# A change to a kernel

A Trainium2 kernel in raw Bass. Each change is traced through the code before it is run; then its result is given, and at the end why.

## The inputs

From the reference program:

~~~python
D_MODEL = 1024
BATCH = 1
SEQ = 1024
DEPTH = 1
DEC_BATCH = 8
DEC_SEQ = 8
PAST_LEN = 1024
PAGE_SIZE = 128
H_M = 4
DH_M = D_MODEL // 2 // H_M
W_M = H_M * DH_M
H_S = 8
DH_S = D_MODEL // 2 // H_S
W_S = H_S * DH_S
N_IN = 4 * W_M + 2 * H_M + 3 * W_S
MLSTM_CHUNK = 64
SB_QBLOCK = 128
SB_BIAS_INIT = -7.0
GATE_SOFTCAP = 15.0
PEER_HEADS = 8
PEER_NKEYS = 128
PEER_NEXPERTS = PEER_NKEYS * PEER_NKEYS
PEER_DKEY = 256
PEER_TOPK = 16
PEER_BLOCK = 128
EPS = 1e-6
kernel_name = 'hymba_mlstm_stickbreak_peer_step'
~~~

The reference program's inputs, by name, type and shape:

~~~text
x_prompt: float32 [1, 1024, 1024]
x_sample: float32 [8, 8, 1024]
cache_sb_k: float32 [1, 80, 128, 8, 64]
cache_sb_v: float32 [1, 80, 128, 8, 64]
state_mlstm_C: float32 [1, 8, 4, 128, 128]
state_mlstm_n: float32 [1, 8, 4, 128]
state_mlstm_m: float32 [1, 8, 4]
page_table: int32 [8, 8]
c_prompt: float32 [1, 1024]
c_sample: float32 [8, 1024]
w_ada: float32 [1, 1024, 6144]
b_ada: float32 [1, 6144]
norm_mix_g: float32 [1, 1024]
norm_ffn_g: float32 [1, 1024]
w_in: float32 [1, 1024, 3592]
b_gates: float32 [1, 8]
qnorm_g: float32 [1, 8, 64]
knorm_g: float32 [1, 8, 64]
sb_bias: float32 [1, 8]
mlstm_head_g: float32 [1, 4, 128]
w_out: float32 [1, 1024, 1024]
w_query: float32 [1, 1024, 2048]
sub_keys_a: float32 [1, 128, 128]
sub_keys_b: float32 [1, 128, 128]
expert_u: float32 [1, 16384, 1024]
expert_v: float32 [1, 16384, 1024]
~~~

## The kernel

This version passes the check below. Parts that the changes do not touch are left out, as marked.

~~~python
from contextlib import ExitStack
import numpy as np
import concourse.bass as bass
from concourse import mybir
ALU = mybir.AluOpType
ACT = mybir.ActivationFunctionType
AX = mybir.AxisListType
F32 = mybir.dt.float32
BF16 = mybir.dt.bfloat16
I32 = mybir.dt.int32
U32 = mybir.dt.uint32
ds = bass.ds
P = 128
D = 1024
KD = D // P
SEQ = 1024
NT = SEQ // P
NB = 8
SQ = 8
NS = NB * SQ
PAST = 1024
PAGE = 128
NPG = PAST // PAGE
HM, DM = 4, 128
HS, DS = 8, 64
WM, WS = HM * DM, HS * DS
NIN = 4 * WM + 2 * HM + 3 * WS
TT = SEQ + NS
CAP = 15.0
EPS = 1e-6
HIDE = -1e30
PH, NK, DK, TK = 8, 128, 128, 16
NE = NK * NK
KX = PH * TK
HT = 32
D0, D1 = 4, 8
TD = (D1 - D0) * P
GATHER_TILES = [0, 1, 2, 3, NT]
# ... lines 39 to 44 stand in the diff
FAR = float(2 * NE)
STEPS, SOFT_STEP = 2 * PH + 1 + PH + PH // 2 + 1, 2 * PH + PH
EXP_LN = "natural_log_exp_and_others"
class Signal:
    def __init__(self, sem, per=1, ahead=0):
        self.sem, self.per, self.ahead = sem, per, ahead
    def at(self, k, n=None):
# ... lines 52 to 54 left out
def build(nc, io):
    ctx = ExitStack()
    with ctx:
        scopes = [(ctx, [])]
        def sem(name):
            scope, held = scopes[-1]
            held.append(scope.enter_context(nc.semaphore(name)))
            return held[-1]
        def pool_dma_sem(name):
            return ctx.enter_context(nc.semaphore(name))
# ... lines 65 to 88 left out
        mod_d = dram("mod_d", (1 + NB, 6 * D))
        mix_d = dram("mix_d", ((NT + 1) * P, 4 * WM))
        sq_d = dram("sq_d", ((NT + 1) * P, WS))
        x1_d = dram("x1_d", ((NT + 1) * P, D))
        shared = dict(nc=nc, pool_dma_sem=pool_dma_sem, io=io, sem=sem, signal=signal, reached=reached, prime=prime,
                      mod_d=mod_d, mix_d=mix_d, sq_d=sq_d, x1_d=x1_d)
        outer = ExitStack()
        with outer:
# ... lines 97 to 103 left out
            with nc.sbuf_tensor("w_in_sb", [P, KD, NIN], F32) as w_in_sb:
# ... lines 105 to 107 left out
            with nc.sbuf_tensor("cols", [P, NT + 1, P], F32) as cols, \
                 nc.sbuf_tensor("bm_rows", [HM, TT], F32) as bm_rows, \
                 nc.sbuf_tensor("carry_all", [P, HM, NT + NB], F32) as carry_all, \
                 nc.sbuf_tensor("w_out_sb", [P, KD, D], F32) as w_out:
# ... lines 112 to 114 left out
                with nc.sbuf_tensor("hcat_s", [P, D], F32) as hcat_s, \
                     nc.sbuf_tensor("past_K", [P, 2, NPG, WS], F32) as Kp, \
                     nc.sbuf_tensor("past_V", [P, 2, NPG, WS], F32) as Vp, \
                     nc.sbuf_tensor("past_rows", [P, NB * NPG], I32) as rows:
                    shared.update(hcat_s=hcat_s, Kp=Kp, Vp=Vp, rows=rows, past_v_in=pool_dma_sem("past_v_in"),
                                  past_k_in=[pool_dma_sem(f"past_k_in{n}") for n in range(4)])
                    phase(sample_mlstm, **shared)
                    phase(sample_attention, **shared)
# ... lines 123 to 130 stand in the diff
    NC_, CH = 6 * D // 512, 512
    NBUF = 3
    with ExitStack() as ctx:
        sb = lambda n, s, d=F32: ctx.enter_context(nc.sbuf_tensor(n, s, d))
        ps = lambda n, s, d=F32: ctx.enter_context(nc.psum_tensor(n, s, d))
        R = 1 + NB
# ... lines 137 to 166 left out
        def _(pool):
# ... lines 168 to 171 left out
            for n in range(NC_):
                if n >= 2:
                    pool.wait_ge(mod_added, n - 1)
                bias = io["b_ada"][0:1, n * CH:(n + 1) * CH].broadcast_to([R, CH])
# ... lines 176 to 230 left out
def load_rows(eng, dst, mod_d, col, sample):
    if sample:
        src = mod_d[1:1 + NB, col:col + D].unsqueeze(1).broadcast_to([NB, SQ, D])
    else:
        src = mod_d[0:1, col:col + D].broadcast_to([P, D])
    return eng.dma_start(dst, src)
def projection(nc, io, sem, signal, reached, prime, mod_d, mix_d, sq_d, ident, w_in_sb, w_in_loaded, gate_rows, **_):
    with ExitStack() as ctx:
        sb = lambda n, s, d=F32: ctx.enter_context(nc.sbuf_tensor(n, s, d))
        ps = lambda n, s, d=F32: ctx.enter_context(nc.psum_tensor(n, s, d))
        x = sb("x", [P, D])
        gain, shift = sb("gain", [P, D]), sb("shift", [P, D])
# ... lines 243 to 249 left out
        ssq, ssh = sb("ssq", [P, 1]), sb("ssh", [P, 2, HS])
        rstd, rsh = sb("rstd", [P, 1]), sb("rsh", [P, 2, HS])
# ... lines 252 to 258 left out
        consts_in, mods_in = sem("consts_in"), sem("mods_in")
        x_in, x_free = signal("x_in", 16), signal("x_free", 1, 1)
# ... lines 261 to 264 left out
        gate_a, gate_v, gate_t, gate_c = signal("gate_a", 2), signal("gate_v", 3), signal("gate_t"), signal("gate_c")
# ... lines 266 to 283 left out
            def load(k, sample):
                reached(sp, x_free, x_free.ago(k))
                if sample:
                    load_rows(sp, gain[0:NS, :], mod_d, D, True).then_inc(mods_in, 16)
                    load_rows(sp, shift[0:NS, :], mod_d, 0, True).then_inc(mods_in, 16)
                    sp.wait_ge(mods_in, 64)
                    sp.dma_start(x[0:NS, :], io["x_sample"].rearrange("b q d -> (b q) d")).then_inc(x_in.sem, 16)
                else:
                    sp.dma_start(x[:, :], io["x_prompt"][0, ds(k * P, P), :]).then_inc(x_in.sem, 16)
# ... lines 293 to 452 left out
def gates(nc, io, sem, signal, reached, ident, gate_rows, cols, bm_rows, carry_all, sel_head, **_):
    NCH = NT + NB
    with ExitStack() as ctx:
        sb = lambda n, s, d=F32: ctx.enter_context(nc.sbuf_tensor(n, s, d))
        ps = lambda n, s, d=F32: ctx.enter_context(nc.psum_tensor(n, s, d))
# ... lines 458 to 548 left out
    SLOTS = NT * HS
    with ExitStack() as ctx:
        sb = lambda n, s, d=F32: ctx.enter_context(nc.sbuf_tensor(n, s, d))
        ps = lambda n, s, d=F32: ctx.enter_context(nc.psum_tensor(n, s, d))
        gate_a = sb("gate_a_rows", [P, D])
# ... lines 554 to 556 left out
        after = sb("after", [P, P])
# ... lines 558 to 568 left out
        den, ssq, fac = sb("den", [P, 2, HM]), sb("m_ssq", [P, HM]), sb("fac", [P, HM])
# ... lines 570 to 602 left out
            def load(k):
                if k >= 1:
                    sp.wait_ge(mix_free, k)
                    sp.wait_ge(up_out, k)
                sp.dma_start(mx[:, :, :], mix_d[k * P:(k + 1) * P, :].rearrange("p (j n) -> p j n", j=4)).then_inc(mix_in, 16)
                sp.dma_start(v1[:, :, 0:DM], mix_d[k * P:(k + 1) * P, 2 * WM:3 * WM].rearrange("p (h n) -> p h n", h=HM)).then_inc(mix_in, 16)
# ... lines 609 to 962 left out
    at = bass.IndirectOffsetOnAxis(rows[:, g * 2 * NPG + n:g * 2 * NPG + n + 1], 0)
# ... lines 964 to 967 left out
        sb = lambda n, s, d=F32: ctx.enter_context(nc.sbuf_tensor(n, s, d))
# ... lines 969 to 983 left out
        den, ssq, fac, junk = sb("s_den", [NS, 2, HM]), sb("s_ssq", [NS, HM]), sb("s_fac", [NS, HM]), sb("s_junk", [NS, P])
        table, table_f = sb("s_table", [P, NB * NPG], I32), sb("s_table_f", [P, NB * NPG])
        lane, lane_f = sb("s_lane", [P, 1], I32), sb("s_lane_f", [P, 1])
        table_in, lane_set, rows_set = sem("s_table_in"), sem("s_lane_set"), sem("s_rows_set")
        psQ, psN, psE = ps("s_psQ", [P, 2 * HM, NS]), ps("s_psN", [P, NBH]), ps("s_psE", [P, 512])
# ... lines 989 to 1015 left out
            def keep(a, pattern, base, cm, fill):
                pool.affine_select(out=a, in_=a, compare_op=ALU.is_ge, fill=fill, base=base, pattern=pattern, channel_multiplier=cm)
                pool.drain()
# ... lines 1019 to 1176 left out
        sb = lambda n, s, d=F32: ctx.enter_context(nc.sbuf_tensor(n, s, d))
        ps = lambda n, s, d=F32: ctx.enter_context(nc.psum_tensor(n, s, d))
        gate_a = sb("a_gate", [NS, D])
# ... lines 1180 to 1191 left out
        bias = sb("a_bias", [P, 1])
# ... lines 1193 to 1227 left out
            def keep(a, pattern, base, cm, op=ALU.is_ge, fill=0.0):
                pool.affine_select(out=a, in_=a, compare_op=op, fill=fill, base=base, pattern=pattern, channel_multiplier=cm)
                pool.drain()
# ... lines 1231 to 1458 left out
        sb = lambda n, s, d=F32, new=sb: new(f"{name}_{n}", s, d)
# ... lines 1460 to 1464 left out
        self.found, self.found_i = sb("found", [P, KX]), sb("found_i", [P, KX], I32)
        self.gates, self.gsum = sb("gates", [P, PH, TK]), sb("gsum", [P, PH])
# ... lines 1467 to 1469 left out
def choose(dve, c, scores, scores_in, soft_v, soft_a, nth):
# ... lines 1471 to 1518 left out
    dve.tensor_reduce(c.gsum[:, :], c.gates[:, :, :], AX.X, ALU.add)
    dve.drain()
    dve.reciprocal(c.gsum[:, :], c.gsum[:, :])
    dve.drain()
# ... lines 1523 to 1545 stand in the diff
        ps = lambda n, s, d=F32: ctx.enter_context(nc.psum_tensor(n, s, d))
        ident = sb("r_ident", [P, P])
        hT_g = sb("hT_g", [P, KD, P])
        w_q = sb("w_query_sb", [P, 2, KD, 512])
        sub, sub_rows = sb("sub_keys_T", [P, 2, NK]), sb("sub_keys", [P, 2, NK])
        gain, shift = sb("r_gain", [P, D]), sb("r_shift", [P, D])
        xp, hf = sb("r_x", [P, 2, D]), sb("hf", [P, D])
        qT = sb("qT", [P, 2, 4, P])
        sc, sg = sb("scores", [P, 2, 2 * PH, NK]), sb("scores_g", [P, 2 * PH, NK])
        c = Choice(sb, "r")
        number, number_i = sb("number", [P, NK]), sb("number_i", [P, NK], I32)
        ab = sb("ab", [P, 2, KX])
        ssq, rstd = sb("r_ssq", [P, 1]), sb("r_rstd", [P, 1])
# ... lines 1559 to 1591 stand in the diff
                    sp.wait_ge(q_out, n - 1)
                sp.dma_start(w_q[:, n % 2, :, :], io["w_query"][0, :, n % NG * 512:(n % NG + 1) * 512].rearrange("(k p) n -> p k n", p=P)).then_inc(wq_in[n % 2], 16)
            def keep(d, quarter):
                q = d * (P // HT) + quarter
                sp.wait_ge(g_kept, d * (P // GT) + (quarter + 1) * HT // GT)
                sp.dma_start(G_d[q], gs[:, q % NS_, :, :]).then_inc(g_stored[q % NS_], 16)
            load(0)
            for n, name in enumerate(("sub_keys_a", "sub_keys_b")):
                sp.dma_start(sub_rows[:, n, :], io[name][0]).then_inc(sub_in, 16)
# ... lines 1601 to 1631 stand in the diff
        def _(pool):
            pool.iota(number_i[:, :], [[1, NK]], base=0, channel_multiplier=0)
            pool.iota(c.far_i[:, :], [[1, NC]], base=0, channel_multiplier=0)
            pool.memset(ident[:, :], 0.0)
            pool.drain()
            pool.affine_select(out=ident[:, :], in_=ident[:, :], compare_op=ALU.not_equal, fill=1.0, base=0,
# ... lines 1638 to 1643 stand in the diff
            pe.wait_ge(set_up, 1)
            pe.transpose(psT[:, 0:NK], sub_rows[:, 0, :], ident[:, :])
            pe.transpose(psT[:, NK:2 * NK], sub_rows[:, 1, :], ident[:, :]).then_inc(sub_t, 1)
            pe.wait_ge(sub_c, 1)
            def turn(i):
                pe.wait_ge(h_d, i + 1)
# ... lines 1650 to 1655 left out
            def queries(i, k, g):
# ... lines 1657 to 1661 left out
                if n >= 1:
                    pe.wait_ge(q_copied, n)
# ... lines 1664 to 1668 left out
            def score(i, g):
                n = NG * i + g
                pe.wait_ge(q_copied, n + 1)
                if n >= 1:
                    pe.wait_ge(sc_copied, n)
                for u in range(4):
# ... lines 1675 to 1681 stand in the diff
                pe.transpose(psT[:, P:2 * P], ab[:, 1, :], ident[:, :])
                pe.transpose(psT[:, 2 * P:3 * P], c.gates[:, :, :].rearrange("p h k -> p (h k)"), ident[:, :]).then_inc(made_t, 1)
            def spread(i):
                pe.wait_ge(oa_set, i + 1)
                pe.wait_ge(ob_set, i + 1)
                if i >= 2:
                    pe.wait_ge(g_kept, i - 1)
                for t in range(GT):
# ... lines 1690 to 1719 stand in the diff
                    act.wait_ge(q_out, NG * (before(k) + 1))
                act.activation(turned(k, slice(0, 4)), psT[:, 0:512].rearrange("p (j t) -> p j t", t=P)[:, :, 0:rows(k)], ACT.Copy).then_inc(hT_a, 1)
            def copy_queries(i, g):
                n = NG * i + g
# ... lines 1724 to 1737 stand in the diff
                for t in range(GT):
                    m = act.activation(oa[:, i % NO, t, :], oa[:, i % NO, t, :], ACT.Copy, scale=kT[:, d % 2, 2, n * GT + t:n * GT + t + 1])
                m.then_inc(oa_set, 1)
            def keep(i):
                q, t0 = i * GT // HT, i * GT % HT
                act.wait_ge(g_out, i + 1)
# ... lines 1744 to 1761 stand in the diff
                        if 2 <= at < 2 + NG:
# ... lines 1763 to 1795 stand in the diff
                dve.wait_ge(h_t, i + 1)
                if not is_dense(k) and nth_kept[k] >= 1:
                    dve.wait_ge(q_out, NG * (before(k) + 1))
                dve.tensor_copy(turned(k, slice(4, 8)), psT[:, 512:1024].rearrange("p (j t) -> p j t", t=P)[:, :, 0:rows(k)]).then_inc(hT_v, 1)
            def keep_picks(d):
                dve.wait_ge(made_t, d + 1)
                dve.tensor_copy(kT[:, d % 2, :, :], psT[:, 0:3 * P].rearrange("p (j t) -> p j t", t=P)).then_inc(kT_set, 1)
                dve.drain()
            def hot(i, d, n):
# ... lines 1805 to 1813 stand in the diff
                dve.tensor_scalar(ab[:, 0, :], ab[:, 1, :], ROUND, -ROUND, ALU.add, ALU.add)
                dve.drain()
# ... lines 1816 to 1838 stand in the diff
                    next(pieces, None)
# ... lines 1840 to 1857 stand in the diff
    FOLD, RIPE, KEEP, LOAD = PB, 2 * PB, 3 * PB, 4 * PB
    with ExitStack() as ctx:
        sb = lambda n, s, d=F32: ctx.enter_context(nc.sbuf_tensor(n, s, d))
        ps = lambda n, s, d=F32: ctx.enter_context(nc.psum_tensor(n, s, d))
# ... lines 1862 to 1866 left out
        g = sb("e_g", [P, 2, TD // HT, GA, HT])
        W = sb("e_W", [P, NW, TD])
        gate, gate_s = sb("e_gate", [P, D]), sb("e_gate_s", [NS, D])
        x1 = sb("e_x1", [P, D])
# ... lines 1871 to 1877 stand in the diff
        set_up = sem("e_setup")
# ... lines 1879 to 1881 left out
        pu_in, pv_in = [pool_dma_sem(f"pick_u_in{i}") for i in range(NGU)], [pool_dma_sem(f"pick_v_in{i}") for i in range(NGV)]
        xg_in, xr_in, fold_in, y_kept = pool_dma_sem("x_rows_in"), pool_dma_sem("x1_rows_in"), pool_dma_sem("fold_in"), pool_dma_sem("y_rows_kept")
        dotted, acted, spent, y_set = sem("dotted"), sem("acted"), sem("spent"), sem("y_set")
        sc_in = pool_dma_sem("sc_in")
        soft_v, soft_a, made = sem("e_soft_v"), sem("e_soft_a"), sem("e_made")
        block = ctx.enter_context(nc.Block())
        u_rows = io["expert_u"][0].rearrange("(a b) d -> a b d", b=P)
        v_rows = io["expert_v"][0].rearrange("(a b) d -> a b d", b=P)
        half_cols = lambda half: slice(half * 512, (half + 1) * 512)
        fin_x = lambda k: u[:, k, :] if k < NU else uT[:, 0, :, :].rearrange("p c e -> p (c e)")
        pace = lambda q: (first[q] - first[q - 1]) // STEPS
# ... lines 1893 to 1899 stand in the diff
            load_rows(sp, gate_s[:, :], mod_d, 5 * D, True).then_inc(gate_in, 16)
            load_rows(sp, gate[:, :], mod_d, 5 * D, False).then_inc(gate_in, 16)
# ... lines 1902 to 1918 left out
            sp.wait_ge(u_turned, 2 * NK)
            sp.wait_ge(h_out, NK)
            for k in range(ND):
                sp.dma_start(fin_x(k), x1_d[(D0 + k) * P:(D0 + k + 1) * P, :]).then_inc(x1_in, 16)
            for k in range(ND):
                sp.wait_ge(f_done, k + 1)
                sp.dma_start(io["y_prompt"][0, (D0 + k) * P:(D0 + k + 1) * P, :], fin_x(k)).then_inc(f_kept, 16)
            sp.wait_ge(f_kept, 16 * ND)
        @block.gpsimd
# ... lines 1928 to 1934 stand in the diff
            pool.affine_select(out=ident[:, :], in_=ident[:, :], compare_op=ALU.not_equal, fill=1.0, base=0,
# ... lines 1936 to 1966 stand in the diff
                if q >= 1 and j == KEEP:
                    keep(q - 1)
                if j == LOAD:
                    load_x(q)
            def keep(q):
                tile = jobs[q][0]
                pool.wait_ge(y_set, q + 1)
                if q == QS:
                    pool.dma_start(io["y_sample"].rearrange("b q d -> (b q) d"), x1[0:NS, :]).then_inc(y_kept, 16)
                else:
                    pool.dma_start(io["y_prompt"][0, tile * P:(tile + 1) * P, :], x1[:, :]).then_inc(y_kept, 16)
            def load_x(q):
# ... lines 1979 to 1981 left out
                pool.dma_start(x1[0:r, :], x1_d[tile * P:tile * P + r, :]).then_inc(xr_in, 16)
# ... lines 1983 to 2034 left out
        def _(act):
            act.preload_act_table_set("gelu_and_others")
            def keep(a, half):
                act.wait_ge(u_turned, 2 * a + half + 1)
                if a >= 2 and half == 0:
                    act.wait_ge(h_out, a - 1)
                act.activation(uT[:, a % 2, 4 * half:4 * half + 4, :], psU[:, half, :].rearrange("p (j e) -> p j e", e=P), ACT.Copy).then_inc(u_kept, 1)
# ... lines 2042 to 2044 left out
            def soften(q):
                act.wait_ge(soft_v, q)
                act.activation(c.gates[:, :, :], c.gates[:, :, :], ACT.Exp).then_inc(soft_a, 1)
            gelus, softs = 0, 0
            keep(0, 0)
            keep(0, 1)
            for a in range(NK):
                b, t = divmod(a, NBK)
                if a + 1 < NK:
                    keep(a + 1, 0)
                    keep(a + 1, 1)
                act.wait_ge(h_out, a + 1)
                if a >= NW:
                    act.wait_ge(y_out, UNITS * ((a - NW) // NBK + 1))
# ... lines 2059 to 2069 stand in the diff
            assert softs == len(soft_at)
        @block.vector
        def _(dve):
# ... lines 2073 to 2092 left out
            def choosing(q):
                scores_in = lambda u: dve.wait_ge(sc_in, 16 * q)
                return choose(dve, c, sc, scores_in, soft_v, soft_a, q - 1)
            def keep_choice(q):
                dve.tensor_copy(ids[:, q % 2, :], c.found_i[:, :])
                dve.tensor_copy(pick_gates[:, q % 2, :], c.gates[:, :, :].rearrange("p h k -> p (h k)"))
                dve.drain()
# ... lines 2100 to 2107 stand in the diff
                dve.tensor_tensor_reduce(junk[:, :], gu[:, i % NGU, :], xg[:, :], 1.0, 0.0, ALU.mult, ALU.add,
                                         dot[:, i // PB % 2, i % PB:i % PB + 1]).then_inc(dotted, 1)
            def spend_pick(i):
                q = job_of(i)
                j = i - first[q]
# ... lines 2113 to 2123 stand in the diff
                                             op0=ALU.mult, op1=ALU.add).then_inc(spent, 1)
                if q == QS + 1 and j == RIPE - 1:
                    dve.wait_ge(fold_in, 16)
                    rows_out(QS, slice(0, NS), acc[0:NS, QS % 2, :], gate_s)
# ... lines 2128 to 2187 left out
def kernel(**inputs):
# ... lines 2189 to 2191 left out
    arrays, io = {}, {}
    for name in _INS:
        a = np.ascontiguousarray(inputs[name])
        arrays[f"in_{name}"] = a
        io[name] = nc.dram_tensor(f"in_{name}", a.shape, mybir.dt.from_np(a.dtype), kind="ExternalInput").ap()
    for name, shape in _OUTS:
        io[name] = nc.dram_tensor(f"out_{name}", shape, F32, kind="ExternalOutput").ap()
# ... lines 2199 to 2201 left out
~~~

## The check

Each version is built for the chip and then run in the instruction-level simulator with its race detector on. The run must end, and the outputs must be finite and agree with the reference within bounds. A version can fail by a data race, a semaphore race, a deadlock, NaN or inf, wrong values, a read of memory that it has not written, or a refusal by the build. The simulator fills memory that was never written with NaN and refuses most reads of bytes that still belong to an earlier tile.

## Change 1, to the kernel above

~~~diff
--- before.py
+++ after.py
@@ -39,6 +39,7 @@
 JOB_TILES = [NT, 0, 1, 2, 3]
 hf_at = lambda k: GATHER_TILES.index(k) * P
 LOW = -3e38
+QR = 32
 ROW_N = [TK // (i + 1) for i in range(TK)]
 ROW_AT = [sum(ROW_N[:i]) for i in range(TK)]
 NC = sum(ROW_N)
@@ -123,8 +124,12 @@
         G_d = dram("G_d", (TD // HT, P, NK, HT))
         hf_d = dram("hf_d", (hf_at(NT) + NS, D))
         sc_d = dram("sc_d", (len(GATHER_TILES) - 1, P, 2 * PH, NK))
-        with nc.sbuf_tensor("XT", [P, KD, TD], F32) as XT,              nc.sbuf_tensor("ids", [P, 2, KX], I32) as ids,              nc.sbuf_tensor("pick_gates", [P, 2, KX], F32) as pick_gates:
-            shared.update(XT=XT, G_d=G_d, hf_d=hf_d, sc_d=sc_d, ids=ids, pick_gates=pick_gates)
+        with nc.sbuf_tensor("XT", [P, KD, TD], F32) as XT, \
+             nc.sbuf_tensor("ids", [P, 2, KX], I32) as ids, \
+             nc.sbuf_tensor("pick_gates", [P, 2, KX], F32) as pick_gates, \
+             nc.sbuf_tensor("x_rows", [P, D], F32) as xg, \
+             nc.sbuf_tensor("acc", [P, 2, D], F32) as acc:
+            shared.update(XT=XT, G_d=G_d, hf_d=hf_d, sc_d=sc_d, ids=ids, pick_gates=pick_gates, xg=xg, acc=acc)
             phase(routing, **shared)
             phase(apply, **shared)
 def modulation(nc, io, sem, pool_dma_sem, signal, reached, prime, mod_d, ident, w_in_sb, w_in_loaded, **_):
@@ -1523,23 +1528,26 @@
     dve.tensor_tensor(c.gates[:, :, :], c.gates[:, :, :], c.gsum[:, :].unsqueeze(2).broadcast_to([P, PH, TK]), ALU.mult)
     dve.drain()
     yield
-def routing(nc, io, sem, mod_d, x1_d, XT, G_d, hf_d, sc_d, ids, pick_gates, **_):
-    NG, GT, NS_, NO = 4, 8, 3, 3
+def routing(nc, io, sem, pool_dma_sem, mod_d, x1_d, XT, G_d, hf_d, sc_d, ids, pick_gates, xg, acc, **_):
+    NG, GT, NS_, NO, NR = 4, 8, 2, 3, 4
     ND = D1 - D0
     ROUND = 1.5 * 2.0 ** 23
     rows = lambda k: P if k < NT else NS
     is_dense = lambda k: D0 <= k < D1
-    rest = [k for k in range(NT + 1) if not is_dense(k)]
-    turns = {-1: [D0]}
-    for j in range(ND):
-        n = len(rest)
-        turns[j] = [D0 + j + 1] * (j + 1 < ND) + rest[j * n // ND:(j + 1) * n // ND]
-    turns[ND] = []
-    asked = [k for j in range(-1, ND + 1) for k in turns[j]]
+    rest = [k for k in range(NT) if not is_dense(k)]
+    turns = {-1: [NT], 0: [D0, rest[0]], 1: [D0 + 1, rest[1]], ND: rest[2:], ND + 1: []}
+    for j in range(2, ND):
+        turns[j] = [D0 + j]
+    chosen = [NT] + list(range(D0, D1))
+    asked = [k for j in range(-1, ND + 2) for k in turns[j]]
     SLOTS = 16
     begin = lambda j, r: r * SLOTS // max(len(turns[j]), 2)
     GS = GATHER_TILES
-    assert sorted(asked) == list(range(NT + 1)) and rest == GS and asked[-1] == NT == JOB_TILES[0]
+    assert sorted(asked) == list(range(NT + 1)) and asked[0] == NT == JOB_TILES[0]
+    def rows_by(j, s):
+        t = max((j - 1) * SLOTS + s, 0)
+        return min(2 * max(t - 1, 0), QR) + min(max(t - QR // 2 - 4, 0), QR)
+    GELU = QR // 2 + 3
     nth_kept = {k: n for n, k in enumerate([k for k in asked if not is_dense(k)])}
     with ExitStack() as ctx:
         sb = lambda n, s, d=F32: ctx.enter_context(nc.sbuf_tensor(n, s, d))
@@ -1559,33 +1567,33 @@
         kT = sb("kT", [P, 2, 3, P])
         oa, ob = sb("hot_a", [P, NO, GT, NK]), sb("hot_b", [P, NO, GT, NK])
         gs = sb("G_stage", [P, NS_, NK, HT])
+        row = sb("r_rows", [P, NR, D])
+        dot, wgt = sb("r_dot", [P, QR]), sb("r_w", [P, QR])
         psT, psQ, psS, psG = ps("r_psT", [P, D]), ps("r_psQ", [P, 512]), ps("r_psS", [P, 512]), ps("psG", [P, 2, GT, NK])
         mods_in, sub_in, set_up, sub_t, sub_c = sem("r_mods_in"), sem("sub_in"), sem("r_setup"), sem("sub_t"), sem("sub_c")
         x_in, x_free, wq_in = [sem(f"r_x_in{i}") for i in range(2)], sem("r_x_free"), [sem(f"wq_in{i}") for i in range(2)]
         ssq_d, rstd_d, h_d, h_t, hT_a, hT_v = (sem(f"r_{n}") for n in ("ssq_d", "rstd_d", "h_d", "h_t", "hT_a", "hT_v"))
         q_out, q_copied, sc_out, sc_copied = sem("q_out"), sem("q_copied"), sem("sc_out"), sem("sc_copied")
         soft_v, soft_a, made, made_t, kT_set = sem("soft_v"), sem("soft_a"), sem("made"), sem("made_t"), sem("kT_set")
-        hf_kept, sg_kept, halves_in = sem("hf_kept"), sem("sg_kept"), sem("halves_in")
+        hf_kept, sg_kept, halves_in = sem("hf_kept"), sem("sg_kept"), pool_dma_sem("halves_in")
+        hf_nt, xg_in, row_in = sem("hf_nt"), pool_dma_sem("r_xg_in"), [pool_dma_sem(f"r_row_in{i}") for i in range(NR)]
+        row_used, acted = sem("r_row_used"), sem("r_acted")
         oa_hot, oa_set, ob_set, g_out, g_kept = sem("oa_hot"), sem("oa_set"), sem("ob_set"), sem("g_out"), sem("g_kept")
         g_stored = [sem(f"g_stored{i}") for i in range(NS_)]
         block = ctx.enter_context(nc.Block())
         turned = lambda k, js: XT[:, js, (k - D0) * P:(k - D0 + 1) * P] if is_dense(k) else hT_g[:, js, 0:rows(k)]
-        scores = lambda k: sc[:, (k - D0) % 2] if is_dense(k) else sg
+        scores = lambda k: sc[:, (k - D0) % 2] if is_dense(k) else sc[:, 1] if k == NT else sg
         before = lambda k: max(asked.index(m) for m in GS if asked.index(m) < asked.index(k))
         def in_turn(j, s):
             return [(asked.index(k), k, s - begin(j, r)) for r, k in enumerate(turns[j])]
         @block.sync
         def _(sp):
-            load_rows(sp, gain[:, :], mod_d, 4 * D, False).then_inc(mods_in, 16)
-            load_rows(sp, shift[:, :], mod_d, 3 * D, False).then_inc(mods_in, 16)
+            load_rows(sp, gain[0:NS, :], mod_d, 4 * D, True).then_inc(mods_in, 16)
+            load_rows(sp, shift[0:NS, :], mod_d, 3 * D, True).then_inc(mods_in, 16)
             def load(i):
                 k = asked[i]
                 if i >= 2:
                     sp.wait_ge(x_free, i - 1)
-                if k == NT:
-                    sp.wait_ge(x_free, i)
-                    load_rows(sp, gain[0:NS, :], mod_d, 4 * D, True).then_inc(mods_in, 16)
-                    load_rows(sp, shift[0:NS, :], mod_d, 3 * D, True).then_inc(mods_in, 16)
                 sp.dma_start(xp[0:rows(k), i % 2, :], x1_d[k * P:k * P + rows(k), :]).then_inc(x_in[i % 2], 16)
             def load_query(n):
                 if n >= 2:
@@ -1601,31 +1609,28 @@
             load_query(0)
             load_query(1)
             load(1)
-            for j in range(-1, ND + 1):
+            sp.wait_ge(x_free, 1)
+            load_rows(sp, gain[:, :], mod_d, 4 * D, False).then_inc(mods_in, 16)
+            load_rows(sp, shift[:, :], mod_d, 3 * D, False).then_inc(mods_in, 16)
+            for j in range(-1, ND + 2):
                 for s in range(SLOTS):
                     for i, k, at in in_turn(j, s):
-                        if at == 0 and i + 2 < len(asked) and asked[i + 2] != NT:
+                        if at == 0 and i + 2 < len(asked):
                             load(i + 2)
-                        if at == 2 and i + 1 < len(asked) and asked[i + 1] == NT:
-                            load(i + 1)
                         if at == 1 and not is_dense(k):
                             sp.wait_ge(h_d, i + 1)
-                            sp.dma_start(hf_d[hf_at(k):hf_at(k) + rows(k), :], hf[0:rows(k), :]).then_inc(hf_kept, 16)
+                            sp.dma_start(hf_d[hf_at(k):hf_at(k) + rows(k), :], hf[0:rows(k), :]).then_inc(hf_nt if k == NT else hf_kept, 16)
                         if 2 <= at < 2 + NG and NG * i + at < NG * len(asked):
                             load_query(NG * i + at)
                         if at == 3 + NG and not is_dense(k) and k != NT:
                             sp.wait_ge(sc_copied, NG * (i + 1))
                             sp.dma_start(sc_d[GS.index(k), 0:rows(k), :, :], sg[0:rows(k), :, :]).then_inc(sg_kept, 16)
-                    if j >= 1 and s % 4 == 3 and s > 3:
-                        keep(j - 1, s // 4 - 1)
-                if j >= 1:
-                    keep(j - 1, P // HT - 1)
-            sp.wait_ge(hf_kept, 16 * len(GS))
+                    if j >= 2 and s % 4 == 3 and s > 3:
+                        keep(j - 2, s // 4 - 1)
+                if j >= 2:
+                    keep(j - 2, P // HT - 1)
+            sp.wait_ge(hf_kept, 16 * (len(GS) - 1))
             sp.wait_ge(sg_kept, 16 * (len(GS) - 1))
-            sp.wait_ge(made, ND + 1)
-            sp.dma_start(ids[NS:P, 0, 0:KX // 2], c.found_i[0:NS, KX // 2:KX]).then_inc(halves_in, 16)
-            sp.dma_start(pick_gates[NS:P, 0, 0:KX // 2], c.gates[0:NS, :, :].rearrange("p h k -> p (h k)")[:, KX // 2:KX]).then_inc(halves_in, 16)
-            sp.wait_ge(halves_in, 32)
             for i in range(NS_):
                 sp.wait_ge(g_stored[i], 16 * len(range(i, ND * P // HT, NS_)))
         @block.gpsimd
@@ -1638,6 +1643,18 @@
                                pattern=[[-1, P]], channel_multiplier=1)
             pool.drain()
             pool.sem_inc(set_up, 1)
+            pool.wait_ge(made, 1)
+            pool.dma_start(ids[NS:P, 0, 0:KX // 2], c.found_i[0:NS, KX // 2:KX]).then_inc(halves_in, 16)
+            pool.dma_start(pick_gates[NS:P, 0, 0:KX // 2], c.gates[0:NS, :, :].rearrange("p h k -> p (h k)")[:, KX // 2:KX]).then_inc(halves_in, 16)
+            pool.wait_ge(hf_nt, 16)
+            for half in range(2):
+                pool.dma_start(xg[half * NS:(half + 1) * NS, :], hf_d[hf_at(NT):hf_at(NT) + NS, :]).then_inc(xg_in, 16)
+            pool.wait_ge(halves_in, 32)
+            for n in range(2 * QR):
+                j, table = n % QR, io["expert_u" if n < QR else "expert_v"][0]
+                if n >= NR:
+                    pool.wait_ge(row_used, n - NR + 1)
+                pool.indirect_dma_start(row[:, n % NR, :], None, table, bass.IndirectOffsetOnAxis(ids[:, 0, j:j + 1], 0)).then_inc(row_in[n % NR], 16)
         @block.tensor
         def _(pe):
             pe.wait_ge(sub_in, 32)
@@ -1675,7 +1692,7 @@
                     m = pe.matmul(psS[:, u * P:(u + 1) * P], qT[:, n % 2, u, :], sub[:, u % 2, :], start=True, stop=True)
                 m.then_inc(sc_out, 1)
             def turn_picks(d, last):
-                pe.wait_ge(made, d + 1)
+                pe.wait_ge(made, d + 2)
                 pe.wait_ge(hT_a, last)
                 pe.wait_ge(hT_v, last)
                 pe.transpose(psT[:, 0:P], ab[:, 0, :], ident[:, :])
@@ -1690,30 +1707,31 @@
                     m = pe.matmul(psG[:, i % 2, t, :], ob[:, i % NO, t, :], oa[:, i % NO, t, :], start=True, stop=True)
                 m.then_inc(g_out, 1)
             done = 0
-            for j in range(-1, ND + 1):
+            for j in range(-1, ND + 2):
                 for s in range(SLOTS):
-                    if s == 0 and j >= 1:
-                        turn_picks(j - 1, done)
+                    if s == 0 and j >= 2:
+                        turn_picks(j - 2, done)
                     for i, k, at in in_turn(j, s):
                         if at == 1:
-                            if j >= 1:
-                                pe.wait_ge(kT_set, j)
+                            if j >= 2:
+                                pe.wait_ge(kT_set, j - 1)
                             turn(i)
                             done = i + 1
                         if 2 <= at < 2 + NG:
                             queries(i, k, at - 2)
                         if 3 <= at < 3 + NG:
                             score(i, at - 3)
-                    if j >= 1:
-                        spread((j - 1) * SLOTS + s)
+                    if j >= 2:
+                        spread((j - 2) * SLOTS + s)
         @block.scalar
         def _(act):
             act.preload_act_table_set(EXP_LN)
             def norm(i):
                 act.wait_ge(ssq_d, i + 1)
-                act.activation(rstd[:, :], ssq[:, :], ACT.Ln, scale=1.0 / D, bias=EPS)
+                r = rows(asked[i])
+                act.activation(rstd[0:r, :], ssq[0:r, :], ACT.Ln, scale=1.0 / D, bias=EPS)
                 act.drain()
-                act.activation(rstd[:, :], rstd[:, :], ACT.Exp, scale=-0.5).then_inc(rstd_d, 1)
+                act.activation(rstd[0:r, :], rstd[0:r, :], ACT.Exp, scale=-0.5).then_inc(rstd_d, 1)
             def keep_turned(i, k):
                 act.wait_ge(h_t, i + 1)
                 if not is_dense(k) and nth_kept[k] >= 1:
@@ -1724,14 +1742,15 @@
                 act.wait_ge(q_out, n + 1)
                 if n >= 2:
                     act.wait_ge(sc_out, n - 1)
-                act.activation(qT[:, n % 2, :, :], psQ[:, :].rearrange("p (j t) -> p j t", t=P), ACT.Copy).then_inc(q_copied, 1)
+                r = rows(asked[i])
+                act.activation(qT[:, n % 2, :, 0:r], psQ[:, :].rearrange("p (j t) -> p j t", t=P)[:, :, 0:r], ACT.Copy).then_inc(q_copied, 1)
             def copy_scores(i, k, g):
                 n = NG * i + g
                 act.wait_ge(sc_out, n + 1)
-                if g == 0 and is_dense(k) and k - D0 >= 2:
-                    act.wait_ge(made, k - D0 - 1)
-                if g == 0 and not is_dense(k) and nth_kept[k] >= 1:
-                    act.wait_ge(sg_kept, 16 * nth_kept[k])
+                if g == 0 and is_dense(k) and k - D0 >= 1:
+                    act.wait_ge(made, k - D0)
+                if g == 0 and not is_dense(k) and nth_kept[k] >= 2:
+                    act.wait_ge(sg_kept, 16 * (nth_kept[k] - 1))
                 act.activation(scores(k)[:, 4 * g:4 * g + 4, :], psS[:, :].rearrange("p (j t) -> p j t", t=P), ACT.Copy).then_inc(sc_copied, 1)
             def gate_a(i, d, n):
                 act.wait_ge(oa_hot, i + 1)
@@ -1744,18 +1763,24 @@
                 if t0 == 0 and q >= NS_:
                     act.wait_ge(g_stored[q % NS_], 16 * (q // NS_))
                 act.activation(gs[:, q % NS_, :, t0:t0 + GT], psG[:, i % 2, :, :].rearrange("p t a -> p a t"), ACT.Copy).then_inc(g_kept, 1)
-            for j in range(-1, ND + 1):
+            for j in range(-1, ND + 2):
                 for s in range(SLOTS):
                     if 0 <= j <= ND and s == 13:
                         act.wait_ge(soft_v, j + 1)
                         act.activation(c.gates[:, :, :], c.gates[:, :, :], ACT.Exp).then_inc(soft_a, 1)
+                    if (j - 1) * SLOTS + s == GELU:
+                        act.wait_ge(row_used, QR)
+                        act.preload_act_table_set("gelu_and_others")
+                        act.activation(dot[:, :], dot[:, :], ACT.Gelu).then_inc(acted, 1)
+                        act.preload_act_table_set(EXP_LN)
                     for i, k, at in in_turn(j, s):
                         if at == 0:
                             norm(i)
-                    if j >= 1:
-                        gate_a((j - 1) * SLOTS + s, j - 1, s)
+                    if j >= 2:
+                        if j <= ND:
+                            gate_a((j - 2) * SLOTS + s, j - 2, s)
                         if s >= 1:
-                            keep((j - 1) * SLOTS + s - 1)
+                            keep((j - 2) * SLOTS + s - 1)
                     for i, k, at in in_turn(j, s):
                         if at == 1:
                             keep_turned(i, k)
@@ -1763,33 +1788,37 @@
                             copy_queries(i, at - 2)
                         if 3 <= at < 3 + NG:
                             copy_scores(i, k, at - 3)
-                if j >= 1:
-                    keep(j * SLOTS - 1)
+                if j >= 2:
+                    keep((j - 1) * SLOTS - 1)
         @block.vector
         def _(dve):
+            dve.memset(hf[NS:P, :], 0.0)
+            dve.memset(qT[:, :, :, NS:P], 0.0)
+            dve.drain()
             dve.wait_ge(sub_t, 1)
             dve.tensor_copy(sub[:, :, :], psT[:, 0:2 * NK].rearrange("p (a n) -> p a n", a=2)).then_inc(sub_c, 1)
             dve.tensor_copy(number[:, :], number_i[:, :])
             choose_start(dve, c)
             def norm_sum(i, k):
-                if i == 0:
-                    dve.wait_ge(mods_in, 32)
-                if k == NT:
-                    dve.wait_ge(mods_in, 64)
                 dve.wait_ge(x_in[i % 2], 16 * (i // 2 + 1))
                 if i >= 1:
                     dve.wait_ge(h_t, i)
-                    kept_before = sum(not is_dense(m) for m in asked[:i])
+                    dve.wait_ge(hf_nt, 16)
+                    kept_before = sum(not is_dense(m) for m in asked[1:i])
                     if kept_before:
                         dve.wait_ge(hf_kept, 16 * kept_before)
-                dve.tensor_tensor_reduce(hf[:, :], xp[:, i % 2, :], xp[:, i % 2, :], 1.0, 0.0, ALU.mult, ALU.add, ssq[:, :]).then_inc(ssq_d, 1)
+                r = rows(k)
+                dve.tensor_tensor_reduce(hf[0:r, :], xp[0:r, i % 2, :], xp[0:r, i % 2, :], 1.0, 0.0, ALU.mult, ALU.add, ssq[0:r, :]).then_inc(ssq_d, 1)
                 dve.drain()
             def norm_scale(i):
+                if i <= 1:
+                    dve.wait_ge(mods_in, 32 * (i + 1))
                 dve.wait_ge(rstd_d, i + 1)
                 dve.drain()
-                dve.scalar_tensor_tensor(out=hf[:, :], in0=xp[:, i % 2, :], scalar=rstd[:, 0:1], in1=gain[:, :], op0=ALU.mult, op1=ALU.mult)
-                dve.drain()
-                dve.tensor_tensor(hf[:, :], hf[:, :], shift[:, :], ALU.add).then_inc(h_d, 1)
+                r = rows(asked[i])
+                dve.scalar_tensor_tensor(out=hf[0:r, :], in0=xp[0:r, i % 2, :], scalar=rstd[0:r, 0:1], in1=gain[0:r, :], op0=ALU.mult, op1=ALU.mult)
+                dve.drain()
+                dve.tensor_tensor(hf[0:r, :], hf[0:r, :], shift[0:r, :], ALU.add).then_inc(h_d, 1)
                 dve.drain()
                 dve.sem_inc(x_free, 1)
             def keep_turned(i, k):
@@ -1805,9 +1834,17 @@
                 at = slice(n * GT, (n + 1) * GT)
                 if i >= NO:
                     dve.wait_ge(g_out, i - NO + 1)
-                for which, o, done in ((0, oa, oa_hot), (1, ob, ob_set)):
-                    dve.tensor_tensor(o[:, i % NO, :, :], number[:, :].unsqueeze(1).broadcast_to([P, GT, NK]),
-                                      kT[:, d % 2, which, at].unsqueeze(2).broadcast_to([P, GT, NK]), ALU.is_equal).then_inc(done, 1)
+                if d == ND - 1:
+                    for t in range(GT):
+                        col = n * GT + t
+                        m = dve.tensor_scalar(oa[:, i % NO, t, :], number[:, :], kT[:, d % 2, 0, col:col + 1], kT[:, d % 2, 2, col:col + 1],
+                                              ALU.is_equal, ALU.mult)
+                    m.then_inc(oa_set, 1)
+                else:
+                    dve.tensor_tensor(oa[:, i % NO, :, :], number[:, :].unsqueeze(1).broadcast_to([P, GT, NK]),
+                                      kT[:, d % 2, 0, at].unsqueeze(2).broadcast_to([P, GT, NK]), ALU.is_equal).then_inc(oa_hot, 1)
+                dve.tensor_tensor(ob[:, i % NO, :, :], number[:, :].unsqueeze(1).broadcast_to([P, GT, NK]),
+                                  kT[:, d % 2, 1, at].unsqueeze(2).broadcast_to([P, GT, NK]), ALU.is_equal).then_inc(ob_set, 1)
             def split():
                 dve.tensor_scalar(ab[:, 1, :], c.found[:, :], (NK - 1) / 2.0, 1.0 / NK, ALU.subtract, ALU.mult)
                 dve.drain()
@@ -1816,23 +1853,40 @@
                 dve.scalar_tensor_tensor(out=ab[:, 1, :], in0=ab[:, 0, :], scalar=-float(NK), in1=c.found[:, :], op0=ALU.mult, op1=ALU.add)
                 dve.drain()
                 dve.sem_inc(made, 1)
-            for j in range(-1, ND + 1):
+            def use_row(n):
+                dve.wait_ge(row_in[n % NR], 16 * (n // NR + 1))
+                if n == 0:
+                    dve.wait_ge(xg_in, 32)
+                if n == QR:
+                    dve.wait_ge(acted, 1)
+                    dve.tensor_tensor(wgt[:, :], dot[:, :], pick_gates[:, 0, 0:QR], ALU.mult)
+                dve.drain()
+                j, r = n % QR, row[:, n % NR, :]
+                if n < QR:
+                    m = dve.tensor_tensor_reduce(acc[:, 1, :], r, xg[:, :], 1.0, 0.0, ALU.mult, ALU.add, dot[:, j:j + 1])
+                elif j == 0:
+                    m = dve.tensor_scalar(acc[:, 0, :], r, wgt[:, 0:1], None, ALU.mult)
+                else:
+                    m = dve.scalar_tensor_tensor(out=acc[:, 0, :], in0=r, scalar=wgt[:, j:j + 1], in1=acc[:, 0, :], op0=ALU.mult, op1=ALU.add)
+                m.then_inc(row_used, 1)
+            used = 0
+            for j in range(-1, ND + 2):
                 if 0 <= j <= ND:
-                    k = D0 + j if j < ND else NT
+                    k = chosen[j]
                     first = NG * asked.index(k)
                     scores_in = lambda u: dve.wait_ge(sc_copied, first + u // 4 + 1)
                     pieces = choose(dve, c, scores(k), scores_in, soft_v, soft_a, j)
                 else:
                     pieces = iter(())
                 for s in range(SLOTS):
-                    if s == 0 and j >= 1:
-                        keep_picks(j - 1)
+                    if s == 0 and j >= 2:
+                        keep_picks(j - 2)
                     for i, k, at in in_turn(j, s):
                         if at == 0:
                             norm_sum(i, k)
                     next(pieces, None)
-                    if j >= 1:
-                        hot((j - 1) * SLOTS + s, j - 1, s)
+                    if j >= 2:
+                        hot((j - 2) * SLOTS + s, j - 2, s)
                     for i, k, at in in_turn(j, s):
                         if at == 0:
                             norm_scale(i)
@@ -1840,18 +1894,25 @@
                     for i, k, at in in_turn(j, s):
                         if at == 1:
                             keep_turned(i, k)
-                if 0 <= j < ND:
+                    while used < rows_by(j, s):
+                        use_row(used)
+                        used += 1
+                if j == 0:
+                    dve.tensor_copy(ids[0:NS, 0, 0:KX // 2], c.found_i[0:NS, 0:KX // 2])
+                    dve.tensor_copy(pick_gates[0:NS, 0, 0:KX // 2], c.gates[0:NS, :, :].rearrange("p h k -> p (h k)")[:, 0:KX // 2])
+                    dve.drain()
+                    dve.sem_inc(made, 1)
+                elif j <= ND and j >= 1:
                     split()
-            dve.tensor_copy(ids[0:NS, 0, 0:KX // 2], c.found_i[0:NS, 0:KX // 2])
-            dve.tensor_copy(pick_gates[0:NS, 0, 0:KX // 2], c.gates[0:NS, :, :].rearrange("p h k -> p (h k)")[:, 0:KX // 2]).then_inc(made, 1)
-def apply(nc, io, sem, pool_dma_sem, mod_d, x1_d, XT, G_d, hf_d, sc_d, ids, pick_gates, **_):
+def apply(nc, io, sem, pool_dma_sem, mod_d, x1_d, XT, G_d, hf_d, sc_d, ids, pick_gates, xg, acc, **_):
     NBK, NU, NW, NY, GA = 8, 3, 9, 4, 4
     ND = D1 - D0
     NBLK = NK // NBK
     UNITS = 2 * ND
     NGU, NGV, PB, LAG = 5, 4, 8, 12
-    jobs = [(k, KX if k < NT else KX // 2) for k in JOB_TILES]
+    jobs = [(k, KX if k < NT else KX // 2 - QR) for k in JOB_TILES]
     QS = 0
+    column = lambda q, j: j + QR if q == QS else j
     PICKS = sum(n for _, n in jobs)
     first = [sum(n for _, n in jobs[:q]) for q in range(len(jobs))]
     job_of = lambda i: max(q for q in range(len(jobs)) if first[q] <= i)
@@ -1871,7 +1932,6 @@
         sc = sb("e_scores", [P, 2 * PH, NK])
         c = Choice(sb, "e")
         gu, gv = sb("pick_u", [P, NGU, D]), sb("pick_v", [P, NGV, D])
-        xg, acc = sb("x_rows", [P, D]), sb("acc", [P, 2, D])
         junk = sb("e_junk", [P, D], BF16)
         dot, wgt = sb("pick_dot", [P, 2, PB]), sb("pick_w", [P, 2, PB])
         psU, psH, psY = ps("psU", [P, 2, 512]), [ps(f"psH{i}", [P, 512]) for i in range(2)], [ps(f"psY{i}", [P, 512]) for i in range(NY)]
@@ -1893,7 +1953,7 @@
         piece_at = {first[q - 1] + n * pace(q): (q, n) for q in range(1, len(jobs)) for n in range(STEPS)}
         soft_at = [i for i, (q, n) in piece_at.items() if n == SOFT_STEP]
         beside = lambda units: units * 2
-        by_tiles = lambda tiles: tiles * 5 // 2
+        by_tiles = lambda tiles: tiles * 9 // 4
         picks_by = lambda a: min(by_tiles(a + 1) + beside(UNITS * (max(a - 1, 0) // NBK)), PICKS)
         @block.sync
         def _(sp):
@@ -1928,7 +1988,6 @@
         def _(pool):
             def load_scores(q):
                 pool.dma_start(sc[:, :, :], sc_d[GATHER_TILES.index(jobs[q][0])]).then_inc(sc_in, 16)
-            load_scores(1)
             pool.iota(c.far_i[:, :], [[1, NC]], base=0, channel_multiplier=0)
             pool.memset(ident[:, :], 0.0)
             pool.drain()
@@ -1936,31 +1995,27 @@
                                pattern=[[-1, P]], channel_multiplier=1)
             pool.drain()
             pool.sem_inc(set_up, 1)
+            load_scores(1)
             def fetch_u(i):
                 q = job_of(i)
                 tile, j = jobs[q][0], i - first[q]
-                if j == 0:
-                    if q >= 1:
-                        pool.wait_ge(made, q)
-                        if q + 1 < len(jobs):
-                            load_scores(q + 1)
-                        pool.wait_ge(dotted, i)
-                    if q == QS:
-                        for half in range(2):
-                            pool.dma_start(xg[half * NS:(half + 1) * NS, :], hf_d[hf_at(NT):hf_at(NT) + NS, :]).then_inc(xg_in, 16)
-                    else:
-                        pool.dma_start(xg[:, :], hf_d[hf_at(tile):hf_at(tile) + P, :]).then_inc(xg_in, 16)
+                if j == 0 and q >= 1:
+                    pool.wait_ge(made, q)
+                    if q + 1 < len(jobs):
+                        load_scores(q + 1)
+                    pool.wait_ge(dotted, i)
+                    pool.dma_start(xg[:, :], hf_d[hf_at(tile):hf_at(tile) + P, :]).then_inc(xg_in, 16)
                 if i >= NGU:
                     pool.wait_ge(dotted, i - NGU + 1)
                 pool.indirect_dma_start(gu[:, i % NGU, :], None, io["expert_u"][0],
-                                        bass.IndirectOffsetOnAxis(ids[:, q % 2, j:j + 1], 0)).then_inc(pu_in[i % NGU], 16)
+                                        bass.IndirectOffsetOnAxis(ids[:, q % 2, column(q, j):column(q, j) + 1], 0)).then_inc(pu_in[i % NGU], 16)
             def fetch_v(i):
                 q = job_of(i)
                 j = i - first[q]
                 if i >= NGV:
                     pool.wait_ge(spent, i - NGV + 1)
                 pool.indirect_dma_start(gv[:, i % NGV, :], None, io["expert_v"][0],
-                                        bass.IndirectOffsetOnAxis(ids[:, q % 2, j:j + 1], 0)).then_inc(pv_in[i % NGV], 16)
+                                        bass.IndirectOffsetOnAxis(ids[:, q % 2, column(q, j):column(q, j) + 1], 0)).then_inc(pv_in[i % NGV], 16)
                 if q == QS + 1 and j == FOLD:
                     pool.wait_ge(spent, first[q])
                     pool.dma_start(acc[0:NS, QS % 2, :], acc[NS:P, QS % 2, :], accum_op=ALU.add).then_inc(fold_in, 16)
@@ -2059,11 +2114,11 @@
                 act.activation(W[:, a % NW, :], psH[a % 2][:, :], ACT.Gelu).then_inc(h_act, 1)
                 done = picks_by(a) if not (t == 0 and b >= 1) else min(by_tiles(a + 1) + beside(UNITS * b), PICKS)
                 while (gelus + 1) * PB <= done:
+                    if softs < len(soft_at) and soft_at[softs] < (gelus + 1) * PB:
+                        softs += 1
+                        soften(softs)
                     pick_gelu(gelus)
                     gelus += 1
-                    if softs < len(soft_at) and soft_at[softs] < gelus * PB:
-                        softs += 1
-                        soften(softs)
             while gelus < PICKS // PB:
                 pick_gelu(gelus)
                 gelus += 1
@@ -2100,8 +2155,8 @@
                 dve.sem_inc(made, 1)
             def dot_pick(i):
                 q = job_of(i)
-                if i == first[q]:
-                    dve.wait_ge(xg_in, 16 * (q + 2))
+                if i == first[q] and q >= 1:
+                    dve.wait_ge(xg_in, 16 * q)
                 dve.wait_ge(pu_in[i % NGU], 16 * (i // NGU + 1))
                 if i <= LAG:
                     dve.drain()
@@ -2113,11 +2168,11 @@
                 m, o = divmod(i, PB)
                 if o == 0:
                     dve.wait_ge(acted, m + 1)
-                    dve.tensor_tensor(wgt[:, m % 2, :], dot[:, m % 2, :], pick_gates[:, q % 2, j:j + PB], ALU.mult)
+                    dve.tensor_tensor(wgt[:, m % 2, :], dot[:, m % 2, :], pick_gates[:, q % 2, column(q, j):column(q, j) + PB], ALU.mult)
                 dve.wait_ge(pv_in[i % NGV], 16 * (i // NGV + 1))
                 dve.drain()
                 sums_q = acc[:, q % 2, :]
-                if i == first[q]:
+                if i == first[q] and q != QS:
                     dve.tensor_scalar(sums_q, gv[:, i % NGV, :], wgt[:, m % 2, o:o + 1], None, ALU.mult).then_inc(spent, 1)
                 else:
                     dve.scalar_tensor_tensor(out=sums_q, in0=gv[:, i % NGV, :], scalar=wgt[:, m % 2, o:o + 1], in1=sums_q,
~~~

### Trace

1. The hunks in order.
 - `QR = 32` is added.
 - `xg` and `acc` move from `apply` to the scope around both phases.
 - `routing`: `NS_` 3→2, `NR=4`, new `turns` with NT first, `rows_by`, `GELU`.
 - Buffers `row` [P,4,D], `dot`, `wgt`; semaphores `hf_nt`, `xg_in`, `row_in`, `row_used`, `acted`.
 - SP: sample mods first, prompt mods after `x_free`≥1; `keep` shifts by one j.
 - Pool: half copies, `xg` loads, 64 indirect gathers.
 - PE: `made` d+2, j shift. ACT: partial rows, score waits, `GELU`.
 - DVE: memsets, partial norm, `hot` variant, `use_row`, ids copy at j=0.
 - `apply`: job 0 has 32 picks, `column`, xg waits, pacing, soften order.

2. Turns. `rest`=[0,1,2,3], ND=4: turns[-1]=[8], [0]=[4,0], [1]=[5,1], [2]=[6], [3]=[7], [4]=[2,3], [5]=[]. `asked`=[8,4,0,5,1,6,7,2,3], sorted 0..8, asked[0]=8: the assert holds. `chosen`=[8,4,5,6,7]; tile chosen[j] is asked in turn j-1, so its scores exist. `begin` gives 0 and 8.

3. Space. `gs` loses one slot, 128·32·4=16384 bytes. Added in routing: `row` 16384, `dot`+`wgt` 256, `xg` 4096, `acc` 8192, so a net 12544 more. Does it fit? The other sizes in routing are partly left out, so the total cannot be formed. In `apply` `xg`/`acc` only move.

4. Mods. SP loads sample gain and shift, rows 0:64, `mods_in` 32; after `x_free`≥1 the prompt rows. `x_free` is incremented after the drain of `norm_scale(0)`'s last read. `norm_scale(0)` waits 32, `norm_scale(1)` 64. Could 32 be met by the second pair? It is issued only after `x_free` 1, which needs 32 first. Closed. `load(1)` precedes the wait and fills xp slot 1; `load(0)` slot 0. `load(i+2)` at at==0 waits `x_free`≥i+1. For i=0: SP at turn -1 s=0 loads 2 after `x_free` 1. Fine.

5. hf. DVE memsets rows 64:128 once; NT norm writes 0:64. PE `turn(0)` transposes hf, with rows beyond 64 finite. `norm_sum(1)` waits `h_t`≥1, `hf_nt`≥16: SP stores at at==1, s=1 of turn -1. Kept_before for i=1: asked[1:1] empty; i=3: asked[1:3]=[4,0], one, 16. Pool's read of `hf_d` waits `hf_nt` 16. `hf_kept` ends at 64 = 16·4. Does hf store of tile 0 get ordered before i=3? Yes, by that wait.

6. qT. Memset columns 64:128 of both slots, then ACT writes 0:64 for NT. Is ACT's later write of 64:128 (i=1) ordered after the memset? DVE drains, then reaches `h_d` increments; ACT waits `q_out`, downstream of `h_d` and PE. Closed. Scores of NT go to `sc[:,1]`, 128 rows all written from zero q columns: finite.

7. Score buffers. NT in sc[:,1]; tile 4 →sc[:,0], 5→sc[:,1], 6→0, 7→1. `copy_scores` for dense k: k=5 waits `made`≥1, k=6 ≥2, k=7 ≥3. `made` 1 is after NT choice (j=0), 2 after tile 4 (j=1), 3 after tile 5. Tile 5 at turn 1 overwrites sc[:,1], NT chosen in turn 0, `made`≥1. Tile 6 over tile 4: `made`≥2, emitted at the end of DVE turn 1, while tile 6 is in turn 2. Right. `sg`: nth_kept 8:0, 0:1, 1:2, 2:3, 3:4; k=0 no wait, k=1 ≥16, k=2 ≥32, k=3 ≥48. Matches SP storing at at==7. For tile 0 begin 8, s=15 within 16.

8. `made` increments: j=0 one, j=1..4 split, total 5. `turn_picks(d)` waits d+2: d=0 at j=2 waits 2, after tile 4's split at j=1. `c.gates` is then overwritten by the next choose and `ab` by the next split: `keep_picks` at s=0 of j=2 waits `made_t` before that `next(pieces)`. At j=0 the NT found/gates are read by Pool DMAs after `made` 1; the choice j=1 overwrites `c.found_i` and `c.gates`. What orders this? `choose` is left out for where it writes `found_i` and gates; DVE has no `halves_in` wait. But `use_row`: `rows_by(1,s)`: t=s, 2·max(s-1,0), so at s=2 two rows are used, after `row_in`, which follows Pool's wait `halves_in`≥32. So use_row(0) at end of s=2 of j=1 orders all later pieces behind the halves. Pieces at s=0,1,2 precede it. STEPS says 2·PH+1+PH+PH//2+1=30 yields per choice, with `SOFT_STEP`=24; the loop has further `next` lines unseen (one printed, one apparently at 1839). Early pieces are the 16 top-k scans over scores; gates come at about step 24, s≈12. `found_i` presumably later. So closed on the printed constants.

9. ACT's Exp at s==13 waits `soft_v` j+1; two pieces per slot put step 24 at s=12. For j=0..4 `chosen` positions agree; nth=j.

10. Row pacing. `rows_by(0,s)`=0 as t=max(-16+s,0)=0. j=1: s=2→2, s=15→28; j=2,s=0 (t=16): 30; s=1 (t=17): 32; s=2: t=18, 32; t=20: min(0)... t-20; t=21→33. `GELU`=19: j=2, s=3: `row_used`≥32, met at s=1. use_row(32) at t=21, s=5 waits `acted`. End: t=52 → 64, j=4, s=4. Used 64. Any cycle? At j=2 s=3 ACT waits `row_used` 32: DVE at s=0 of j=2 needs `made_t`, from PE turn_picks; PE s=0 waits `made` 2 and hT of earlier turns, ready. DVE `hot` i=0 to 2 needs no `g_out`. DVE norm_sum(5) then norm_scale at s=0 needs `rstd_d`, which ACT gives in s=0, before `gate_a`. DVE s=1 keep_turned. Good. At t=21 DVE waits `acted`, given by ACT s=3; ACT by then needs PE progress on keep(1), copy_queries. PE at s=3 needs `oa_set`,`ob_set`, earlier DVE slots. No loop. Exp at s=13 of j=1 does not depend on rows.

11. Gathers. `row_used` by Pool: n-NR+1. `row_in[n%4]` 16·(n//4+1). Slot reuse needs `row_used`. Ids rows 0:64 written by DVE before `made` 1 with drain, 64:128 by DMA with `halves_in` 32. `xg` all 128 rows loaded, xg_in 32. `dot` gelu in place, read at n=32 after `acted`. `use_row(n==QR)` writes `wgt`, then drains; later rows read it. `acc[:,1,:]` is a scratch output. `dve.drain()` precedes each row, so the accumulation into `acc[:,0]` is ordered.

12. `hot`, d==3: `tensor_scalar` with two pointer scalars from fp32 kT, same partitions, legal; `oa_set` incremented by DVE. `oa_set` in earlier slots is incremented by ACT, i up to 47; DVE's increments begin at i=48. PE waits `oa_set`≥i+1. Is the ACT increment for i=47 ordered before DVE's for i=48? DVE at i=48 waits `g_out`≥46: that follows spread(45), needing `oa_set`≥46. ACT increments 47 and 48 (i=46, 47) may be outstanding when DVE posts for i=48. So PE's wait for 47 (spread(46)) could be met by 46 ACT increments plus DVE's one.

13. Is some other line ordering it? DVE at j=5, s=0: `keep_picks(3)` waits `made_t`≥4. PE issues turn_picks(3) at s=0 of j=5 after spread(47), the last of j=4, in program order; spread(47) waits `oa_set`≥48. `made_t` 4 thus arrives only after 48 ACT increments. So DVE's 49th increment follows. Closed by `dve.wait_ge(made_t, d + 1)`.

14. ob: `ob_set` only DVE. ACT gate_a skipped at j=5, `oa_hot` stops at 48: consistent. PE's j=5 `kT_set` wait only with turns; spread relies on DVE's. psT at turn_picks(3): waits `hT_a`≥9, all. At j=2: turn waits `kT_set`≥1 before psT reuse. Good.

15. `gs` with two slots: `keep` waits g_stored 16·(q//2); 16 quarters, SP's final wait 16·8. SP keep(j-2) for d=0..3, at j=2..5. In turn 4 SP waits: keep(2,·) after `hf` stores in slot order; ACT may wait `g_stored` for q-2. SP at j=4, s=15 stores tile 3's sg: tile 3 begins 8, at==7 s=15, `sc_copied` 36, ACT copies g=3 at at=6, s=14. ACT keep at s=14 needs q=2's quarter, stored q=0 at s=7. SP order s=7 stores quarter 0. But two slots: ACT begins quarter 2 at i=8 in s=9, needs slot of q-2=0, SP issues at s=7 after `g_kept` 4, fine.

16. `apply`: job 0 has 32 picks, first[1]=32, pace(1)=32//30=1; piece steps at 0..29, soft at 24. Gelu batches of 8: soft_at 24 < 32 is now softened before pick_gelu(3) which covers 24..31. Does DVE's `spent` of batch wait on acted while choice waits soft? DVE at pick 24's choice step posts `soft_v`, step 29 waits `soft_a`; ACT's soften precedes pick_gelu(3), which needs `dotted` 32. That reversal avoids a cycle. Other jobs: pace 128//30=4, soft at first+96; the batch containing it at boundary is softened first: `soft_at < (gelus+1)*PB`. PICKS=544; by 9/4: 128·9/4=288 plus 2·8·15=240 gives 528, remainder looped after. For ACT at `done` bounds, soften happens only with the batch, consistent with DVE by `picks_by`. Would softs reach all 4? last soft_at=first[3]+96=384, yes. `xg_in` in apply counts q=1→16, matches. The Pool overwrite of `xg` waits `dotted` 32. `acc[:,0]` continues, then fold: `spent` first[1]. `acc[:,1]` first pick overwritten by `tensor_scalar`.

17. `load_scores(1)` moved after set_up; phase end covers the sc_d stores with `sg_kept` 64. Pool's `halves_in` DMAs issue on Pool with pool semaphores, met once. `xg_in` in `apply` is another pool semaphore, name "x_rows_in" versus "r_xg_in". DVE waits through `xg_in` and the last `row_in`.

18. Forecast: nothing followed to a failure. The riskiest new access is Pool's read of `c.found_i` against the next choice, closed by `use_row(0)` at s=2 of turn 1 before the late pieces; the residual risk is the unformed SBUF total, 12544 bytes larger, and the unseen `choose` body. A pass is expected.

Verdict before the run: it passes the check (chance of passing: 69 in 100).

### Result

The version deadlocked.

~~~text
DeadlockException: Deadlock detected!
simulate(): machine quiescent with 41 timeline(s) still parked — deadlock:
  core 0 I-13536: parked on SemWait { wait: SyncWait { sync_type: semaphore, id: 188, ant_name: Some("e_y_out"), wait_mode: sem_ge_imm, wait_value: Some(16), wait_reg: None }, receive_overhead_ns: 0 }
  core 0 I-14420: parked on SemWait { wait: SyncWait { sync_type: semaphore, id: 169, ant_name: Some("dotted"), wait_mode: sem_ge_imm, wait_value: Some(61), wait_reg: None }, receive_overhead_ns: 8 }
  core 0 I-18854: parked on SemWait { wait: SyncWait { sync_type: semaphore, id: 187, ant_name: Some("e_y_added"), wait_mode: sem_ge_imm, wait_value: Some(11), wait_reg: None }, receive_overhead_ns: 29 }
[cut]
~~~

## Trying a fix

The message parks a wait for `dotted` at 61, `i - NGU + 1` of Pool's `fetch_u(65)`. Since `fetch_u(64)` passed its wait for 60, `dotted` stands at 60: DVE stopped after pick 59. With `LAG` 12 it is then likely in `spend_pick(47)`, which is `q == QS + 1` and `j == RIPE - 1`, 32+15, where it calls `rows_out(QS, ...)`. That body is left out and likely waits `xr_in`, raised only by `load_x`. `load_x(q)` runs at `j == LOAD`, `4 * PB`, 32. The change's `KX // 2 - QR` cut job 0 to 32 picks, j 0 to 31, so `load_x(0)` is never issued. The waits for `e_y_out` 16 and `e_y_added` 11 likely follow from the stopped DVE; the remaining lines are cut. A repair can load the sample's x1 rows inside job 0. `KEEP`, 24, is free there, as job 0 has no earlier output to keep; the other jobs retain `LOAD`.

~~~diff
--- before.py
+++ after.py
@@ -2022,5 +2022,5 @@
                 if q >= 1 and j == KEEP:
                     keep(q - 1)
-                if j == LOAD:
+                if j == (KEEP if q == QS else LOAD):
                     load_x(q)
             def keep(q):
~~~

Job 0 now reaches its load at j=24, so the sample output gets its rows before pick 47, and `keep(0)` can pass. Later jobs have 128 picks and reach 24 and 32 as before. No space is added, and the loads count five again. The remaining risk lies in the left-out start of `load_x` and in a race or wrong value that the deadlock hid; the softening points 128, 256 and 384 recount without a cycle. Chance of passing: 84 in 100.

The patched version passed the check.

The run confirms that issuing `load_x(0)` inside job 0 ends the deadlock; the patched version was not run on a chip. It does not show by itself which line Vector was parked on: the body of `rows_out` and the pairing of dots with spends were guessed at from left-out lines. The patch cures the fault, adds no wait and gives up no part of the change. The other jobs still load at `LOAD`.

## Why change 1 failed

The deciding rule comes from the code: an action fired by an equality on an index happens only if the index takes that value within its job. `if j == LOAD:` was safe in the older kernel, where job 0 had `KX // 2` = 64 picks and so reached j = 32.

A chip would hang likewise on the same missing increment; not run.

The trace in hindsight. Step 16 went wrong. It took "job 0 has 32 picks, first[1]=32" and recounted gelu batches and softening, but never tested the triggers keyed on `j`; it checked only the fold, by its `spent` wait. Asking who issues the sample's x1 rows, and at which `j`, would have found the gap.

Step 18 then named the residual risks as the SBUF total and the unseen `choose` body, though the fault lay in printed lines.

Step 15 also misplaces a quarter: counted from the start of the turn, `keep` at s = 14 handles i = 13, which is in quarter 3; quarter 2 begins at i = 8, s = 9, as its own last sentence says. Step 8 calls the second `next(pieces, None)` unseen, but line 1839 is printed. Step 10 says that the Exp at j = 1 does not depend on rows; it does, since Vector posts `soft_v` after earlier `use_row` waits in its program order, though this closes no cycle. The counts in steps 10, 13 and 16 (rows 28, 30, 32; `oa_set` 48; PICKS 544) recount correctly.

To carry over. When a change shortens a loop or a job, check each action triggered by an equality on its index, such as `j == LOAD`, against the new last index, and look for who waits on an action that no longer fires.
